# A change to a kernel

A Trainium2 kernel in Tile for eight cores. Each change is traced through the code before it is run; then its result is given, and at the end why.

## The inputs

From the reference program:

~~~python
D_MODEL = 1024
BATCH = 1
SEQ = 512
DEPTH = 1
GLA_HEADS = 4
GLA_DK = 128
GLA_DV = 128
GLA_RANK = 16
GLA_TAU = 16.0
GLA_CHUNK = 64
CONV_CH = D_MODEL // 2
CONV_K = 3
SWA_Q_HEADS = 8
SWA_KV_HEADS = 2
SWA_HEAD_DIM = 64
SWA_WINDOW = 128
D_FF = 2816
FFN_CONV_K = 3
N_BRANCH = 3
EPS = 1e-6
MIX_SIZES = (
    GLA_HEADS * GLA_DK,
    GLA_HEADS * GLA_DK,
    GLA_HEADS * GLA_DV,
    GLA_HEADS * GLA_DV,
    GLA_RANK,
    CONV_CH,
    CONV_CH,
    CONV_CH,
    SWA_Q_HEADS * SWA_HEAD_DIM,
    SWA_KV_HEADS * SWA_HEAD_DIM,
    SWA_KV_HEADS * SWA_HEAD_DIM,
    N_BRANCH * D_MODEL,
)
D_IN_TOTAL = sum(MIX_SIZES)
kernel_name = 'hybrid_gla_shortconv_swa_sink_block'
_drawn_inputs = setup_float32
def setup_float32(seed: int = 0) -> dict:
    key = jax.random.key(0)
    ks = jax.random.split(key, 17)
    f32 = jnp.float32
    def nrm(k, shape, scale):
        return jax.random.normal(k, shape, f32) * scale
    return {
        'x': nrm(ks[0], (BATCH, SEQ, D_MODEL), 1.0),
        'g_mix': 1.0 + nrm(ks[1], (DEPTH, D_MODEL), 0.02),
        'w_in': nrm(ks[2], (DEPTH, D_MODEL, D_IN_TOTAL), D_MODEL ** -0.5),
        'gla_w_alpha': nrm(ks[3], (DEPTH, GLA_RANK, GLA_HEADS * GLA_DK), GLA_RANK ** -0.5),
        'gla_b_alpha': nrm(ks[4], (DEPTH, GLA_HEADS * GLA_DK), 0.02),
        'gla_norm_g': 1.0 + nrm(ks[5], (DEPTH, GLA_HEADS * GLA_DV), 0.02),
        'conv_w': nrm(ks[6], (DEPTH, CONV_K, CONV_CH), CONV_K ** -0.5),
        'swa_sinks': nrm(ks[7], (DEPTH, SWA_Q_HEADS), 0.5),
        'w_gla_o': nrm(ks[8], (DEPTH, GLA_HEADS * GLA_DV, D_MODEL), (GLA_HEADS * GLA_DV) ** -0.5),
        'w_conv_o': nrm(ks[9], (DEPTH, CONV_CH, D_MODEL), CONV_CH ** -0.5),
        'w_swa_o': nrm(ks[10], (DEPTH, SWA_Q_HEADS * SWA_HEAD_DIM, D_MODEL), (SWA_Q_HEADS * SWA_HEAD_DIM) ** -0.5),
        'w_o': nrm(ks[11], (DEPTH, D_MODEL, D_MODEL), D_MODEL ** -0.5),
        'g_ffn': 1.0 + nrm(ks[12], (DEPTH, D_MODEL), 0.02),
        'w_up': nrm(ks[13], (DEPTH, D_MODEL, 2 * D_FF), D_MODEL ** -0.5),
        'ffn_conv_w': nrm(ks[14], (DEPTH, FFN_CONV_K, 2 * D_FF), FFN_CONV_K ** -0.5),
        'w_down': nrm(ks[15], (DEPTH, D_FF, D_MODEL), D_FF ** -0.5),
        'g_final': 1.0 + nrm(ks[16], (D_MODEL,), 0.02),
    }
def setup_float32(seed=0):
    import zlib
    import numpy as np
    out = dict(_drawn_inputs(seed))
    spreads = {}
    factors = {'gla_b_alpha': 8.0,
     'gla_norm_g': 8.0,
     'swa_sinks': 34.157,
     'g_ffn': 4.452,
     'g_final': 8.157}
    for name, (base, spread) in spreads.items():
        noise = np.random.default_rng([zlib.crc32(name.encode()), seed]).standard_normal(out[name].shape)
        drawn = base * np.exp(spread * noise) if base else spread * noise
        out[name] = __import__('jax').numpy.asarray(drawn.astype(out[name].dtype))
    for name, factor in factors.items():
        out[name] = (out[name] * factor).astype(out[name].dtype)
    return out
def setup_inputs():
    return {k: jnp.asarray(v).astype(jnp.bfloat16) for k, v in setup_float32(0).items()}
~~~

## The kernel

This version passes the check below. Parts that the changes do not touch are left out, as marked.

~~~python
import concourse.bass as bass
from concourse import mybir
from concourse.masks import make_identity
from concourse.kernels.custom_comms.mesh import (
    tile_mesh_allgather_device,
    tile_mesh_alltoall_device,
)
BF = mybir.dt.bfloat16
F32 = mybir.dt.float32
U8 = mybir.dt.uint8
A = mybir.AluOpType
F = mybir.ActivationFunctionType
X = mybir.AxisListType.X
G8 = [list(range(8))]
ALL = ("core_a", "core_b", "hbm")
EPS = 1e-6
OFF = dict(gq=0, gk=512, gv=1024, gr=1536, ga=2048, cx=2064, cb=2576, cc=3088,
           sq=3600, sk=4112, sv=4240, gt=4368)
def input_shard_spec():
    return {
        "w_gla_o": (None, None, ALL),
        "w_conv_o": (None, None, ALL),
        "w_swa_o": (None, None, ALL),
        "w_o": (None, None, ALL),
        "w_down": (None, ALL, None),
        "g_ffn": (None, ALL),
    }
def kernel(tc, ins, outs):
    nc = tc.nc
    V, S, P, T, D = nc.vector, nc.scalar, nc.gpsimd, nc.tensor, nc.sync
# ... lines 31 to 41 left out
    with tc.sbuf_pool(name="sb", bufs=1) as sb, tc.psum_pool(name="ps", bufs=1) as pp:
        def psum(name, bank, dt=F32):
            return pp.tile([128, 512 if dt == F32 else 1024], dt, name=name, tag=f"b{bank}", bufs=1)
        zi = [0]
        def zbank():
            zi[0] += 1
            return zi[0] % 2
        S.preload_act_table_set("natural_log_exp_and_others")
        grow = sb.tile([1, 1024], BF, name="grow")
        D.dma_start(grow[:], ins["g_mix"][0:1, :])
        xb = [sb.tile([128, 1024], BF, name=f"xb{b}", tag="xb", bufs=4) for b in range(4)]
        for b in range(4):
            D.dma_start(xb[b][:], x[b * 128:(b + 1) * 128, :])
        def load_w(name, off):
            t = sb.tile([128, 8, 128], BF, name="w_" + name)
            D.dma_start(t[:], w_in[:, :, bass.ds(off, 128)])
            return t
        row1 = sb.tile([1, 130], BF, name="row1")
        row5 = sb.tile([5, 128], BF, name="row5")
        frow = sb.tile([3, 2, 352], BF, name="frow")
        gfrow = sb.tile([1, 128], BF, name="gfrow")
        wskga = sb.tile([128, 8, 80], BF, name="wskga")
        D.dma_start(wskga[:, :, 0:64], w_in[:, :, bass.ds((j_d // 2) * 64 + OFF["sk"], 64)])
        D.dma_start(wskga[:, :, 64:80], w_in[:, :, OFF["ga"]:OFF["ga"] + 16])
        walpha = sb.tile([128, 128], BF, name="walpha")
# ... lines 67 to 73 left out
        wv = sb.tile([128, 8, 192], BF, name="wv")
# ... lines 75 to 80 left out
        wcc = load_w("cc", j_d * 128 + OFF["cc"])
        for i in range(2):
            D.dma_start(frow[:, i, :], ins["ffn_conv_w"][0][:, bass.ds(pd * 352 + i * 2816, 352)])
        wcb = load_w("cb", j_d * 128 + OFF["cb"])
        D.dma_start(gfrow[:], ins["g_final"][bass.ds(pd * 128, 128)].unsqueeze(0))
        wgt = [load_w(f"gt{i}", pd * 128 + (OFF["gt"] + 1024 * i)) for i in (2, 0, 1)]
        wbo = []
        for i, n in enumerate(("w_swa_o", "w_gla_o", "w_conv_o")):
            t = sb.tile([128, 4, 128], BF, name="t" + n)
            D.dma_start(t[:], ins[n][0].rearrange("(k p) n -> p k n", p=128))
            wbo.append(t)
        wo = sb.tile([128, 8, 128], BF, name="wo")
        D.dma_start(wo[:], ins["w_o"][0].rearrange("(k p) n -> p k n", p=128))
        wup = [sb.tile([128, 8, 352], BF, name=f"wup{i}") for i in range(2)]
        w_up = ins["w_up"][0].rearrange("(k p) n -> p k n", p=128)
        wdn = sb.tile([128, 3, 1024], BF, name="wdn")
        ones = sb.tile([128, 128], BF, name="ones")
        V.memset(ones[:], 1.0)
        eps = sb.tile([128, 1], F32, name="eps")
        P.memset(eps[:], EPS)
        ident = sb.tile([128, 128], BF, name="ident")
        make_identity(nc, ident[:])
        wz = sb.tile([128, 512], BF, name="wz")
        V.memset(wz[:], 0.0)
        identf = sb.tile([128, 128], F32, name="identf")
        make_identity(nc, identf[:])
        onesf = sb.tile([128, 128], F32, name="onesf")
        P.memset(onesf[:], 1.0)
        onec = sb.tile([128, 1], F32, name="onec")
        P.memset(onec[:], 1.0)
        tab = sb.tile([128, 8, 4], F32, name="tab")
        for c in range(8):
# ... lines 113 to 115 left out
            P.memset(tab[:, c, 2:3], float(c % 2))
            P.memset(tab[:, c, 3:4], -1e30 if c % 2 == 0 else 0.0)
        cst = sb.tile([128, 4], F32, name="cst")
        P.tensor_copy(cst[:], tab[:, bass.ds(pp_, 1), :].rearrange("p a b -> p (a b)"))
        def warm(n, bank=None):
            pw = psum("p_w", zbank() if bank is None else bank)
            for _ in range(n):
                T.matmul(pw[:], ident[:], wz[:], start=True, stop=True)
        gbc = sb.tile([128, 1024], BF, name="gbc")
        uT = sb.tile([128, 8, 514], BF, name="uT", tag="bB")
        P.memset(uT[:, :, 0:2], 0.0)
        ss = sb.tile([128, 4], F32, name="ss")
        rs = sb.tile([128, 4], F32, name="rs")
        sqj = sb.tile([128, 1024], BF, name="sqj")
        xg = [sb.tile([128, 1024], BF, name="xg", bufs=4) for _ in range(4)]
        tps = [psum("tp", 2 + b, BF) for b in range(4)]
        def rstd(b):
            S.activation(rs[:, b:b + 1], ss[:, b:b + 1], F.Ln, bias=eps[:], scale=1.0 / 1024)
            S.activation(rs[:, b:b + 1], rs[:, b:b + 1], F.Exp, scale=-0.5)
        def sq_a(b):
            S.activation(sqj[:], xb[b][:], F.Square, accum_out=ss[:, b:b + 1])
            rstd(b)
        def xgm(b):
            V.tensor_tensor(xg[b][:], xb[b][:], gbc[:], A.mult)
        def xgs(b):
            V.tensor_scalar(xg[b][:], xg[b][:], rs[:, b:b + 1], None, A.mult)
        def tpose(b):
            for k in range(8):
                T.transpose(tps[b][:, k * 128:(k + 1) * 128], xg[b][:, k * 128:(k + 1) * 128], ident[:])
        p_xs = psum("p_xs", 6, BF)
        xT = sb.tile([128, 512], F32, name="xT", tag="f2", bufs=7)
        def xtp(b):
            T.transpose(p_xs[:, b * 128:(b + 1) * 128], xb[b][:, bass.ds(pt * 128, 128)], ident[:])
        def cp(b, half):
            dst = uT[:, 4 * half:4 * half + 4, 2 + 128 * b:130 + 128 * b]
            src = tps[b][:, half * 512:half * 512 + 512].rearrange("p (k t) -> p k t", k=4)
            if half:
                S.activation(dst, src, F.Copy)
            else:
                V.tensor_copy(dst, src)
        def cp_v(b, half):
            V.tensor_copy(uT[:, 4 * half:4 * half + 4, 2 + 128 * b:130 + 128 * b],
                          tps[b][:, half * 512:half * 512 + 512].rearrange("p (k t) -> p k t", k=4))
        E = mybir.EngineType
        dist = sb.tile([128, 256], F32, name="dist")
        P.iota(dist[:], pattern=[[-1, 256]], base=128, channel_multiplier=1, allow_small_or_imprecise_dtypes=True)
        P.affine_select(out=dist[:], in_=dist[:], pattern=[[-1, 256]], compare_op=A.is_ge, fill=1e32, base=128, channel_multiplier=1)
        P.affine_select(out=dist[:], in_=dist[:], pattern=[[1, 256]], compare_op=A.is_ge, fill=1e32, base=-1, channel_multiplier=-1)
        bias = [sb.tile([128, 2, 256], F32, name=f"bias{i}") for i in range(2)]
# ... lines 165 to 168 left out
        amf = sb.tile([128, 128], BF, name="amf")
        P.memset(amf[:], 1.0)
        P.affine_select(out=amf[:], in_=amf[:], pattern=[[1, 128]], compare_op=A.is_ge, fill=0.0, base=0, channel_multiplier=-1)
        P.affine_select(out=amf[:, 64:128], in_=amf[:, 64:128], pattern=[[0, 64]], compare_op=A.is_ge, fill=0.0, base=-64, channel_multiplier=1)
        am = sb.tile([128, 2, 128], U8, name="am")
        P.tensor_copy(am[:, 0], amf[:])
        P.tensor_copy(am[:, 1], amf[:])
        NC = (128, 128, 96)
        def proj(w, rhs, m, n, name, bank):
            ps = psum(name, bank)
            for k in range(8):
                T.matmul(ps[0:m, 0:n], w[:, k, 0:m], rhs(k), start=(k == 0), stop=(k == 7))
            return ps
        r_all = lambda k: uT[:, k, 2:514]
        r_own = lambda k: uT[:, k, bass.ds(par_t * 256 + 2, 256)]
        r_cv = lambda k: uT[:, k, bass.ds(par_t * 256, 258)]
        sc1 = sb.tile([128, 3], F32, name="sc1")
        b_al, sink = sc1[:, 0:1], sc1[:, 1:3]
        sc5 = sb.tile([128, 5], F32, name="sc5")
        g_gla, cw, g_f = sc5[:, 0:1], sc5[:, 1:4], sc5[:, 4:5]
        fcw = sb.tile([128, 2, 3, 3], F32, name="fcw")
        gfin = sb.tile([128, 128], BF, name="gfin")
        gaT = sb.tile([128, 512], BF, name="gaT")
        skT = sb.tile([64, 640], BF, name="skT")
        sqT = [sb.tile([64, 256], BF, name=f"sqT{h}") for h in range(2)]
        lab = sb.tile([128, 512], F32, name="lab", tag="f2", bufs=7)
        lam = sb.tile([128, 512], F32, name="lam", tag="f2", bufs=7)
        cum = sb.tile([128, 8, 64], F32, name="cum", tag="f2", bufs=7)
        dev = sb.tile([128, 4, 64], F32, name="dev")
        E1, E2, E3 = (sb.tile([128, 256], F32, name=f"E{i}") for i in (1, 2, 3))
        b16 = sb.tile([128, 1], F32, name="b16")
        al = sb.tile([128, 4], F32, name="al")
        ke = sb.tile([128, 2, 256], BF, name="ke")
        qe = sb.tile([128, 256], BF, name="qe")
        mx, nm, den, es, rd = (sb.tile([128, 2, 2], F32, name=n) for n in ("mx", "nm", "den", "es", "rd"))
        vs = sb.tile([128, 5, 192], BF, name="vs")
        vsw = sb.tile([128, 3, 64], BF, name="vsw")
        kpT = sb.tile([128, 2, 128], BF, name="kpT")
        koT = [sb.tile([128, 2, 128], BF, name=f"koT{i}") for i in range(2)]
        at = sb.tile([128, 2, 128], BF, name="at")
        Tn = sb.tile([128, 4, 128], BF, name="Tn")
# ... lines 210 to 219 left out
        def gather(nm_, src):
            g = sb.tile([128, 8, 256], BF, name="g_" + nm_)
            tile_mesh_allgather_device(tc, g[:], src[:], "R p f -> S p R f", replica_groups=G8, stream=nm_)
            gath[nm_] = g
        lgs = [sb.tile([128, 2, 256], F32, name=f"lg{h}", tag="f2", bufs=7) for h in range(2)]
        prs = [sb.tile([128, 2, 256], BF, name=f"pr{h}") for h in range(2)]
        p_ss = {}
        def s_mm(h):
            p_ss[h] = psum("p_s", 6 + h)
            for i in range(2):
                T.matmul(p_ss[h][:, i * 256:(i + 1) * 256], sqT[h][:, i * 128:(i + 1) * 128],
                         skT[:, bass.ds(par_t * 256 + i * 128, 256)], start=True, stop=True)
        def s_lg(h, i):
            V.tensor_tensor_reduce(lgs[h][:, i], p_ss[h][:, i * 256:(i + 1) * 256], bias[h][:, i], 1.0, sink[:, h:h + 1],
                                   A.add, A.max, accum_out=mx[:, h, i:i + 1])
        def s_nm(h):
            V.tensor_scalar(nm[:, h, :], mx[:, h, :], -1.0, None, A.mult)
        def s_exp(h):
            S.activation(es[:, h, :], nm[:, h, :], F.Exp, bias=sink[:, h:h + 1])
            for i in range(2):
                S.activation(prs[h][:, i], lgs[h][:, i], F.Exp, bias=nm[:, h, i:i + 1], accum_out=den[:, h, i:i + 1])
        def s_den(h):
            V.tensor_tensor(den[:, h, :], den[:, h, :], es[:, h, :], A.add)
        def s_rd(h):
            V.reciprocal(rd[:, h, :], den[:, h, :])
        def s_sc(h, i):
            V.tensor_scalar(prs[h][:, i], prs[h][:, i], rd[:, h, i:i + 1], None, A.mult)
        def pt_mm(h):
            p_pt = psum("p_pt", 6 + h, BF)
            for i in range(2):
                for kb in range(2):
                    c0 = (i * 2 + kb) * 128
                    T.transpose(p_pt[:, c0:c0 + 128], prs[h][:, i, kb * 128:(kb + 1) * 128], ident[:])
            pT = sb.tile([128, 512], BF, name="pT", bufs=2)
            S.activation(pT[:], p_pt[:, 0:512], F.Copy)
            return pT
        def so_mm(h, pT):
            for i in range(2):
                for kb in range(2):
                    c0 = (i * 2 + kb) * 128
                    T.matmul(p_so[64 * h:64 * h + 64, i * 128:(i + 1) * 128], vsw[:, i + kb, :],
                             pT[:, c0:c0 + 128], start=(kb == 0), stop=(kb == 1))
        def v_mm(b, p_v):
            o = (b % 2) * 192
            for k in range(8):
                T.matmul(p_v[:, o:o + 192], uT[:, k, 2 + 128 * b:130 + 128 * b], wv[:, k, :], start=(k == 0), stop=(k == 7))
        def v_cp(b, p_v):
            S.activation(vs[:, 1 + b:3 + b, :], p_v[:, 0:384].rearrange("p (b d) -> p b d", b=2), F.Copy)
        v_own = lambda i: vs[:, bass.ds(par_t * 2 + (1 + i), 1), 0:128].rearrange("p a d -> p (a d)")
        def kt_mm(h):
            for b in (2 * h, 2 * h + 1):
                T.transpose(p_kt[:, b * 128:(b + 1) * 128], ke[:, b // 2, (b % 2) * 128:(b % 2) * 128 + 128], ident[:])
        def U_step(n):
            V.scalar_tensor_tensor(U[:, n + 1, :], U[:, n, :], al[:, n:n + 1], p_kv[:, 128 * n:128 * n + 128], A.mult, A.add)
        wg = {2: wgt[0], 0: wgt[1], 1: wgt[2]}
        NM = ("gl", "cv", "sw")
        th = {}
        def gates(hf):
            for n_, i in enumerate((2, 0, 1)):
                pg = proj(wg[i], lambda k: uT[:, k, 2 + hf * 256:258 + hf * 256], 128, 256, "p_g", (0, 6, 1)[n_])
                th[i, hf] = sb.tile([128, 256], BF, name=f"th{i}{hf}")
                S.activation(th[i, hf][:], pg[:, 0:256], F.Tanh, scale=0.5)
        h = sb.tile([128, 512], F32, name="h", tag="f2", bufs=7)
        ht = sb.tile([128, 4, 128], F32, name="ht", tag="f2", bufs=7)
        rb = sb.tile([128, 512], F32, name="rb", tag="f2", bufs=7)
        aT = sb.tile([128, 3, 512], BF, name="aT")
        es_ = [sb.tile([128, 2, 514], BF, name=f"e{c}") for c in range(3)]
# ... lines 287 to 289 left out
        def mix_y(hf, ii):
            for i in ii:
                for k in range(4):
                    T.matmul(pys[i][:, hf * 256:hf * 256 + 256], wbo[(1, 2, 0)[i]][:, k, :], gath[NM[i]][:, 2 * k + hf, :],
                             start=(k == 0), stop=(k == 3))
        def mix(hf):
            mg = None
            for n_, i in enumerate((2, 0, 1)):
                py = pys[i][:, hf * 256:hf * 256 + 256]
                m = sb.tile([128, 256], F32, name=f"mg{i}", bufs=2)
# ... lines 300 to 302 left out
                else:
                    mo = sb.tile([128, 256], F32 if n_ == 1 else BF, name=f"mgs{n_}", bufs=2)
                    V.tensor_tensor(mo[:], mg[:], m[:], A.add)
                    mg = mo
            mgs.append(mg)
            gm = sb.tile([128, 8, 256], BF, name=f"gm{hf}")
            tile_mesh_allgather_device(tc, gm[:], mg[:], "R p f -> S p R f", replica_groups=G8, stream=f"h{hf}")
            return gm
        def resid_mm(hf, gm):
            p_h = psum("p_h", 2)
            for k in range(8):
                T.matmul(p_h[:, 0:256], wo[:, k, :], gm[:, k, :], start=(k == 0), stop=(k == 7))
            c0 = slice(hf * 256, hf * 256 + 256)
            hp = sb.tile([128, 256], BF, name="hp", bufs=2)
            hsq = sb.tile([128, 256], BF, name="hsq", bufs=2)
            V.scalar_tensor_tensor(h[:, c0], p_h[:, 0:256], 0.5, xT[:, c0], A.mult, A.add)
            S.activation(hsq[:], h[:, c0], F.Square)
            V.tensor_scalar(hp[:], h[:, c0], g_f, None, A.mult)
            gh = sb.tile([128, 8, 256], BF, name=f"gh{hf}", tag=f"gh{hf}")
            tile_mesh_allgather_device(tc, gh[:], hp[:], "R p f -> S p R f", replica_groups=G8, stream=f"h{hf}")
            return hp, hsq, gh
        def resid_send(hf, hsq):
            p_hs = psum("p_hs", 5)
            for b in range(2):
                T.matmul(p_hs[:, b:b + 1], hsq[:, b * 128:(b + 1) * 128], ones[:, 0:1], start=True, stop=True)
            hl = sb.tile([128, 4], BF, name="hl", bufs=2)
            V.tensor_copy(hl[:, 0:2], p_hs[:, 0:2])
            V.tensor_tensor(hl[:, 2:4], p_hs[:, 0:2], hl[:, 0:2], A.subtract)
            gs = sb.tile([128, 8, 4], BF, name=f"gs{hf}")
            tile_mesh_allgather_device(tc, gs[:], hl[:], "R p f -> S p R f", replica_groups=G8, stream=f"s{hf}")
            return gs
        def htok(hf):
            p_ht = psum("p_ht", 5)
            for b in range(2):
                T.transpose(p_ht[:, b * 128:(b + 1) * 128], h[:, hf * 256 + b * 128:hf * 256 + (b + 1) * 128], identf[:])
            S.activation(ht[:, 2 * hf:2 * hf + 2, :].rearrange("p b d -> p (b d)"), p_ht[:, 0:256], F.Copy)
        def rsum(dst, g):
            V.reduce_sum(dst, g.rearrange("p r (c b) -> p b r c", c=2), axis=mybir.AxisListType.XY)
            S.activation(dst, dst, F.Ln, bias=eps[:], scale=1.0 / 1024)
            S.activation(dst, dst, F.Exp, scale=-0.5)
        def norm_a(hf, gh):
            hs = sb.tile([128, 2], F32, name="hs", bufs=2)
            rsum(hs[:], gh[:])
            dg = sb.tile([128, 2, 128], F32, name="dg", bufs=2)
            for b in range(2):
                V.tensor_scalar(dg[:, b], identf[:], hs[:, b:b + 1], None, A.mult)
            return dg
        def norm_b(hf, dg):
            p_rb = psum("p_rb", 5)
            T.matmul(p_rb[:, 0:256], onesf[:], dg[:].rearrange("p b t -> p (b t)"), start=True, stop=True)
            V.tensor_copy(rb[:, hf * 256:hf * 256 + 256], p_rb[:, 0:256])
        pus, tas, cvs, tgs = {}, {}, {}, {}
        def up_mm(hf, c, gh, i):
            n = NC[c]
            if i == 0:
                pus[hf, c] = psum("p_u", (0, 1, 6, 7, 3, 4)[3 * hf + c])
            pu = pus[hf, c]
            for k in range(8):
                T.matmul(pu[0:n, i * 256:i * 256 + 256], wup[i][:, k, c * 128:c * 128 + n], gh[:, k, 0:256], start=(k == 0), stop=(k == 7))
        def up_e(hf, c):
            t0, t1, n = hf * 256, hf * 256 + 256, NC[c]
            V.tensor_tensor(es_[c][0:n, :, 2 + t0:2 + t1], pus[hf, c][0:n, :].rearrange("p (i t) -> p i t", i=2),
                            rb[0:n, t0:t1].unsqueeze(1).broadcast_to([n, 2, 256]), A.mult)
        def up_tap(hf, c, i):
            t0, t1, n = hf * 256, hf * 256 + 256, NC[c]
            e = es_[c][:, i]
            ta = tas[hf, c, i] = sb.tile([128, 256], BF, name="ta", bufs=4)
            S.activation(ta[0:n, :], e[0:n, 1 + t0:1 + t1], F.Copy, scale=fcw[0:n, i, c, 1:2])
            tb = sb.tile([128, 256], BF, name="tb", bufs=4)
            if i and (hf or c):
                P.tensor_scalar(tb[0:n, :], e[0:n, t0:t1], fcw[0:n, i, c, 0:1], None, A.mult)
            else:
                S.activation(tb[0:n, :], e[0:n, t0:t1], F.Copy, scale=fcw[0:n, i, c, 0:1])
            P.tensor_tensor(ta[0:n, :], ta[0:n, :], tb[0:n, :], A.add)
        def up_ei(hf, c, i):
            t0, t1, n = hf * 256, hf * 256 + 256, NC[c]
            V.tensor_tensor(es_[c][0:n, i, 2 + t0:2 + t1], pus[hf, c][0:n, i * 256:i * 256 + 256], rb[0:n, t0:t1], A.mult)
        def up_tap_v(hf, c, i):
            t0, t1, n = hf * 256, hf * 256 + 256, NC[c]
            e = es_[c][:, i]
            ta = tas[hf, c, i] = sb.tile([128, 256], BF, name="ta", bufs=4)
            V.tensor_scalar(ta[0:n, :], e[0:n, t0:t1], fcw[0:n, i, c, 0:1], None, A.mult)
            V.scalar_tensor_tensor(ta[0:n, :], e[0:n, 1 + t0:1 + t1], fcw[0:n, i, c, 1:2], ta[0:n, :], A.mult, A.add)
        def up_cv(hf, c, i):
            t0, t1, n = hf * 256, hf * 256 + 256, NC[c]
            o = cvs[hf, c, i] = sb.tile([128, 256], BF, name=f"cvo{i}", bufs=4)
            V.scalar_tensor_tensor(o[0:n, :], es_[c][0:n, i, 2 + t0:2 + t1], fcw[0:n, i, c, 2:3], tas[hf, c, i][0:n, :], A.mult, A.add)
        def up_silu(hf, c):
            n = NC[c]
            tg = tgs[hf, c] = sb.tile([128, 256], BF, name="tg", bufs=3)
            S.activation(tg[0:n, :], cvs[hf, c, 0][0:n, :], F.Silu)
        def up_out(hf, c):
            t0, t1, n = hf * 256, hf * 256 + 256, NC[c]
            V.tensor_tensor(aT[0:n, c, t0:t1], tgs[hf, c][0:n, :], cvs[hf, c, 1][0:n, :], A.mult)
        pdns = {}
        def dn_mm(u, b, engines):
            for q in range(2):
                pdn = pdns[b, q] = psum("p_dn", ((2, 0), (1, 6), (2, 0), (1, 6))[b][q])
                for c in range(3):
                    n = NC[c]
                    T.matmul(pdn[:], aT[0:n, c, b * 128:b * 128 + 128], wdn[0:n, c, q * 512:(q + 1) * 512], start=(c == 0), stop=(c == 2))
                if engines is not None:
                    dn_cp(u, b, q, engines[q])
        def dn_cp(u, b, q, eng):
            src = pdns[b, q][:].rearrange("p (s d) -> p s d", s=4)
            dst = part_of[u][:, 4 * q:4 * q + 4, b - units[u][0], :]
            if eng is V:
                V.tensor_copy(dst, src)
            else:
                S.activation(dst, src, F.Copy)
        def dn_send(u):
            rq = sb.tile([128, 8, 128 * len(units[u])], BF, name=f"rq{u}")
            tile_mesh_alltoall_device(tc, rq[:], part_of[u].rearrange("p s b d -> p s (b d)"), replica_groups=G8, stream=f"t{u}")
            return rq
        def final_send(u, blocks, rq):
            nb, b0 = len(blocks), blocks[0]
            n = 128 * nb
            p_r = psum("p_r", (7, 3, 4)[u])
            for r in range(8):
                T.matmul(p_r[:, 0:n], ident[:], rq[:, r, :], start=(r == 0), stop=(r == 7))
            h2 = sb.tile([128, nb, 128], F32, name=f"h2{u}")
            V.tensor_tensor(h2[:], p_r[:, 0:n].rearrange("p (b d) -> p b d", b=nb), ht[:, b0:b0 + nb, :], A.add)
            fp = sb.tile([128, n + 2 * nb], BF, name=f"fp{u}")
            fs = sb.tile([128, nb], F32, name=f"fs{u}")
            fj = sb.tile([128, 128], BF, name="fj")
            for b in range(nb):
                S.activation(fj[:], h2[:, b], F.Square, accum_out=fs[:, b:b + 1])
            V.tensor_tensor(fp[:, 0:n].rearrange("p (b d) -> p b d", b=nb), h2[:], gfin[:].unsqueeze(1).broadcast_to([128, nb, 128]), A.mult)
            V.tensor_copy(fp[:, n:n + nb], fs[:])
            V.tensor_tensor(fp[:, n + nb:n + 2 * nb], fs[:], fp[:, n:n + nb], A.subtract)
            gz = sb.tile([128, 8, n + 2 * nb], BF, name=f"gz{u}", tag=("gh0", "gh1", "gz2")[u])
            tile_mesh_allgather_device(tc, gz[:], fp[:], "R p f -> S p R f", replica_groups=G8, stream=f"t{u}")
            return gz
        def final_out(u, blocks, gz):
            nb = len(blocks)
            fr = sb.tile([128, nb], F32, name=f"fr{u}")
            rsum(fr[:], gz[:, :, 128 * nb:130 * nb])
            for i, b in enumerate(blocks):
                ot = sb.tile([128, 1024], BF, name="ot", tag="xb", bufs=4)
                V.tensor_scalar(ot[:].rearrange("p (r d) -> p r d", r=8), gz[:, :, i * 128:(i + 1) * 128], fr[:, i:i + 1], None, A.mult)
                D.dma_start(out[b * 128:(b + 1) * 128, :], ot[:])
        parts = sb.tile([128, 2, 8, 2, 128], BF, name="parts", tag="bB")
        flat = parts[:].rearrange("p h s b d -> p (h s b d)")
        units = [(0, 1), (2,), (3,)]
        part_of = [flat[:, 0:2048].rearrange("p (s b d) -> p s b d", s=8, b=2),
                   flat[:, 2048:3072].rearrange("p (s b d) -> p s b d", s=8, b=1),
                   flat[:, 3072:4096].rearrange("p (s b d) -> p s b d", s=8, b=1)]
        with tc.manual_schedule(engines={E.PE, E.Activation, E.DVE}):
            pgb = [psum("p_gb", (7, 0)[i]) for i in range(2)]
            for i in range(2):
                T.matmul(pgb[i][:], ones[0:1, :], grow[:, i * 512:(i + 1) * 512], start=True, stop=True)
            S.activation(gbc[:, 0:512], pgb[0][:], F.Copy)
            V.tensor_copy(gbc[:, 512:1024], pgb[1][:])
            warm(6)
            xgm(0)
            sq_a(0)
            xgm(1)
            xgs(0)
            sq_a(1)
            tpose(0)
            xtp(0)
            warm(3)
            xgm(2)
            cp(0, 0)
            cp_v(0, 1)
            xgs(1)
            sq_a(2)
            tpose(1)
            xtp(1)
            warm(3)
            xgm(3)
            cp(1, 0)
            cp_v(1, 1)
            xgs(2)
            tpose(2)
            xtp(2)
            warm(3)
            sq_a(3)
            cp(2, 0)
            cp(2, 1)
            xgs(3)
            tpose(3)
            xtp(3)
            cp(3, 0)
            cp(3, 1)
            p_sk = proj(wskga, r_all, 80, 512, "p_sk", 0)
            p_c = psum("p_c", 7)
            T.matmul(p_c[:, 0:1], row1[0:1, 0:128], ones[0:1, 0:1], start=True, stop=True)
            T.matmul(p_c[:, 1:3], ones[0:1, :], row1[0:1, 128:130], start=True, stop=True)
            V.tensor_copy(xT[:], p_xs[:, 0:512])
            V.tensor_copy(sc1[:], p_c[:, 0:3])
            S.activation(gaT[64:80, :], p_sk[64:80, :], F.Copy)
            V.tensor_copy(skT[:, 128:640], p_sk[0:64, :])
            p_sq = proj(wsq, r_own, 128, 256, "p_sq", 1)
            for hh in range(2):
                S.activation(sqT[hh][:], p_sq[64 * hh:64 * hh + 64, 0:256], F.Copy, scale=0.125)
            p_la = psum("p_la", 2)
            T.matmul(p_la[:], walpha[64:80, :], gaT[64:80, :], start=True, stop=True)
            S.activation(lab[:], p_la[:], F.Abs, bias=b_al)
            V.tensor_scalar(lam[:], p_la[:], b_al, 0.0, A.add, A.min)
            S.activation(lab[:], lab[:], F.Exp, scale=-1.0)
            S.activation(lab[:], lab[:], F.Ln, bias=onec[:])
# ... lines 505 to 557 left out
            U = sb.tile([128, 4, 128], F32, name="U", tag="f2", bufs=7)
# ... lines 559 to 566 left out
            s_sc(1, 1)
            p_at = psum("p_at", 3)
            for i in range(2):
                T.matmul(p_at[:, i * 128:(i + 1) * 128], ke[:, 1, i * 128:(i + 1) * 128],
                         qe[:, i * 128:(i + 1) * 128], start=True, stop=True)
            V.copy_predicated(at[:], am[:], p_at[:, 0:256].rearrange("p (b i) -> p b i", b=2))
            p_gr = proj(wgr, r_own, 128, 256, "p_gr", 5)
            grc = sb.tile([128, 256], F32, name="grc")
            V.tensor_scalar(grc[:], p_gr[:, 0:256], -80.0, None, A.max)
            p_cx = proj(wcx, r_cv, 128, 258, "p_cx", 0)
            cxs = sb.tile([128, 258], BF, name="cxs")
            S.activation(cxs[:], p_cx[:, 0:258], F.Copy)
            pT1 = pt_mm(1)
            sgr = sb.tile([128, 256], F32, name="sgr")
            S.activation(sgr[:], grc[:], F.Exp, scale=-1.0)
            S.activation(sgr[:], sgr[:], F.Ln, bias=onec[:])
            S.activation(sgr[:], sgr[:], F.Exp, scale=-1.0)
            P.tensor_tensor(sgr[:], sgr[:], grc[:], A.mult)
            p_so = psum("p_so", 3)
            so_mm(0, pT0)
            p_o = psum("p_o", 2)
            for i in range(2):
                T.matmul(p_o[:, i * 128:(i + 1) * 128], v_own(i), at[:, i, :], start=True, stop=False)
                for c in range(2):
                    s0 = i * 128 + c * 64
                    T.matmul(p_o[:, s0:s0 + 64], Tn[:, 2 * i + c, :], qe[:, s0:s0 + 64], start=False, stop=(c == 1))
            osq = sb.tile([128, 256], BF, name="osq")
            S.activation(osq[:], p_o[:, 0:256], F.Square)
            p_c2 = psum("p_c2", 6)
            T.matmul(p_c2[:, 0:5], row5[0:5, :], ident[0:5, 0:5], start=True, stop=True)
            for i in range(2):
                for c in range(3):
                    o = 8 + (i * 3 + c) * 3
                    T.matmul(p_c2[0:NC[c], o:o + 3], frow[0:3, i, c * 128:c * 128 + NC[c]], ident[0:3, 0:3], start=True, stop=True)
            T.matmul(p_c2[:, 128:256], ones[0:1, :], gfrow[0:1, :], start=True, stop=True)
            p_cc = proj(wcc, r_cv, 128, 258, "p_cc", 1)
            ca = sb.tile([128, 258], F32, name="ca")
            V.tensor_tensor(ca[:], p_cc[:, 0:258], cxs[:], A.mult)
            so_mm(1, pT1)
            o_sw = sb.tile([128, 256], BF, name="o_sw")
            S.activation(o_sw[:], p_so[:, 0:256], F.Copy)
            gather("sw", o_sw)
            V.tensor_copy(sc5[:], p_c2[:, 0:5])
            fc2 = lambda n, c0, c1: p_c2[0:n, 8:26].rearrange("p (i c k) -> p i c k", i=2, c=3)[:, :, c0:c1]
            V.tensor_copy(fcw[:, :, 0:2], fc2(128, 0, 2))
            V.tensor_copy(fcw[0:96, :, 2:3], fc2(96, 2, 3))
            V.tensor_copy(gfin[:], p_c2[:, 128:256])
            p_ms = psum("p_ms", 4)
            T.matmul(p_ms[:, 0:256], ones[:], osq[:], start=True, stop=True)
            og = sb.tile([128, 256], F32, name="og")
            V.scalar_tensor_tensor(og[:], p_o[:, 0:256], g_gla, sgr[:], A.mult, A.mult)
            orr = sb.tile([128, 256], F32, name="orr")
            S.activation(orr[:], p_ms[:, 0:256], F.Ln, bias=eps[:], scale=1.0 / 128)
            S.activation(orr[:], orr[:], F.Exp, scale=-0.5)
            o_gl = sb.tile([128, 256], BF, name="o_gl")
            V.tensor_tensor(o_gl[:], og[:], orr[:], A.mult)
            gather("gl", o_gl)
            p_cb = proj(wcb, r_own, 128, 256, "p_cb", 5)
            cy = sb.tile([128, 256], F32, name="cy")
            S.activation(cy[:], ca[:, 2:258], F.Copy, scale=cw[:, 2:3])
            S.preload_act_table_set("silu_and_others")
            V.scalar_tensor_tensor(cy[:], ca[:, 1:257], cw[:, 1:2], cy[:], A.mult, A.add)
            V.scalar_tensor_tensor(cy[:], ca[:, 0:256], cw[:, 0:1], cy[:], A.mult, A.add)
            o_cv = sb.tile([128, 256], BF, name="o_cv")
            V.tensor_tensor(o_cv[:], p_cb[:, 0:256], cy[:], A.mult)
            gather("cv", o_cv)
            V.tensor_copy(wup[0][0:1, 0, 0:1], o_cv[0:1, 0:1])
            D.dma_start(wup[0][:], w_up[:, :, bass.ds(pd * 352, 352)])
            gates(0)
            pys = {2: psum("p_y", 7), 0: psum("p_y", 4), 1: psum("p_y", 3)}
            mix_y(0, (2, 0, 1))
            gm0 = mix(0)
            V.tensor_copy(wup[1][0:1, 0, 0:1], mgs[0][0:1, 0:1])
            D.dma_start(wup[1][:], w_up[:, :, bass.ds(pd * 352 + 2816, 352)])
            gates(1)
            S.preload_act_table_set("natural_log_exp_and_others")
            hq = resid_mm(0, gm0)
            mix_y(1, (2, 0))
            gh0, gs0 = hq[2], resid_send(0, hq[1])
            mix_y(1, (1,))
            gm1 = mix(1)
            htok(0)
            up_mm(0, 0, gh0, 0)
            dg = norm_a(0, gs0)
            up_mm(0, 0, gh0, 1)
            norm_b(0, dg)
            up_e(0, 0)
            up_tap(0, 0, 0)
            hq = resid_mm(1, gm1)
            up_tap(0, 0, 1)
            up_mm(0, 1, gh0, 0)
            gh1, gs1 = hq[2], resid_send(1, hq[1])
            V.tensor_copy(wdn[0:1, :, 0:1], hq[0][0:1, 0:3].unsqueeze(2))
            D.dma_start(wdn[:, 0:2, :], ins["w_down"][0][0:256, :].rearrange("(k p) n -> p k n", p=128))
            D.dma_start(wdn[0:96, 2, :], ins["w_down"][0][256:352, :])
            up_mm(0, 1, gh0, 1)
            up_cv(0, 0, 0)
            htok(1)
# ... lines 665 to 667 left out
            for i in range(2):
                up_mm(0, 2, gh0, i)
            dg = norm_a(1, gs1)
            S.preload_act_table_set("silu_and_others")
            up_cv(0, 1, 0)
            up_silu(0, 0)
            up_tap(0, 1, 1)
            up_e(0, 2)
            norm_b(1, dg)
            up_out(0, 0)
            up_silu(0, 1)
            for i in range(2):
                up_mm(1, 0, gh1, i)
            up_tap(0, 2, 0)
            up_tap(0, 2, 1)
            up_cv(0, 1, 1)
            up_out(0, 1)
            up_e(1, 0)
            up_tap(1, 0, 0)
# ... lines 687 to 689 left out
            up_tap(1, 0, 1)
            up_out(0, 2)
            for i in range(2):
                up_mm(1, 1, gh1, i)
            up_e(1, 1)
            up_cv(1, 0, 0)
            up_cv(1, 0, 1)
            up_tap(1, 1, 0)
            up_silu(1, 0)
            up_tap(1, 1, 1)
            up_out(1, 0)
            dn_mm(0, 0, None)
            up_mm(1, 2, gh1, 0)
            dn_cp(0, 0, 0, S)
            up_cv(1, 1, 0)
            up_cv(1, 1, 1)
            up_silu(1, 1)
            up_ei(1, 2, 0)
            up_mm(1, 2, gh1, 1)
            up_tap(1, 2, 0)
            dn_cp(0, 0, 1, V)
            up_out(1, 1)
            up_ei(1, 2, 1)
            up_tap_v(1, 2, 1)
            up_cv(1, 2, 0)
            up_silu(1, 2)
            up_cv(1, 2, 1)
            up_out(1, 2)
            dn_mm(0, 1, (S, V))
            rq0 = dn_send(0)
            S.preload_act_table_set("natural_log_exp_and_others")
            dn_mm(1, 2, (V, S))
            rq1 = dn_send(1)
            dn_mm(2, 3, (V, S))
            rq2 = dn_send(2)
            gz0 = final_send(0, units[0], rq0)
            gz1 = final_send(1, units[1], rq1)
            gz2 = final_send(2, units[2], rq2)
            final_out(0, units[0], gz0)
            final_out(1, units[1], gz1)
            final_out(2, units[2], gz2)
~~~

## The check

Each version is built for the chip and then run in the instruction-level simulator with its race detector on. The run must end, and the outputs must be finite and agree with the reference within bounds. A version can fail by a data race, a semaphore race, a deadlock, NaN or inf, wrong values, a read of memory that it has not written, or a refusal by the build. The simulator fills memory that was never written with NaN and refuses most reads of bytes that still belong to an earlier tile. Tile gives a tile its slot at its first write; tiles of one tag take their slots in the order in which the code first writes them, while other ready work may be reordered; a deadlock over slots is found when the kernel is built.

## Change 1, to the kernel above

~~~diff
--- before.py
+++ after.py
@@ -98,6 +98,8 @@
         V.memset(ones[:], 1.0)
         eps = sb.tile([128, 1], F32, name="eps")
         P.memset(eps[:], EPS)
+        mhalf = sb.tile([128, 2], F32, name="mhalf")
+        P.memset(mhalf[:], -0.5)
         ident = sb.tile([128, 128], BF, name="ident")
         make_identity(nc, ident[:])
         wz = sb.tile([128, 512], BF, name="wz")
@@ -129,12 +131,11 @@
         sqj = sb.tile([128, 1024], BF, name="sqj")
         xg = [sb.tile([128, 1024], BF, name="xg", bufs=4) for _ in range(4)]
         tps = [psum("tp", 2 + b, BF) for b in range(4)]
+        def sq_a(b):
+            S.activation(sqj[:], xb[b][:], F.Square, scale=1.0 / 32, accum_out=ss[:, b:b + 1])
         def rstd(b):
-            S.activation(rs[:, b:b + 1], ss[:, b:b + 1], F.Ln, bias=eps[:], scale=1.0 / 1024)
-            S.activation(rs[:, b:b + 1], rs[:, b:b + 1], F.Exp, scale=-0.5)
-        def sq_a(b):
-            S.activation(sqj[:], xb[b][:], F.Square, accum_out=ss[:, b:b + 1])
-            rstd(b)
+            P.tensor_scalar(ss[:, b:b + 1], ss[:, b:b + 1], EPS, None, A.add)
+            P.tensor_tensor(rs[:, b:b + 1], ss[:, b:b + 1], mhalf[:, 0:1], A.pow)
         def xgm(b):
             V.tensor_tensor(xg[b][:], xb[b][:], gbc[:], A.mult)
         def xgs(b):
@@ -316,7 +317,7 @@
             hp = sb.tile([128, 256], BF, name="hp", bufs=2)
             hsq = sb.tile([128, 256], BF, name="hsq", bufs=2)
             V.scalar_tensor_tensor(h[:, c0], p_h[:, 0:256], 0.5, xT[:, c0], A.mult, A.add)
-            S.activation(hsq[:], h[:, c0], F.Square)
+            S.activation(hsq[:], h[:, c0], F.Square, scale=1.0 / 32)
             V.tensor_scalar(hp[:], h[:, c0], g_f, None, A.mult)
             gh = sb.tile([128, 8, 256], BF, name=f"gh{hf}", tag=f"gh{hf}")
             tile_mesh_allgather_device(tc, gh[:], hp[:], "R p f -> S p R f", replica_groups=G8, stream=f"h{hf}")
@@ -326,8 +327,7 @@
             for b in range(2):
                 T.matmul(p_hs[:, b:b + 1], hsq[:, b * 128:(b + 1) * 128], ones[:, 0:1], start=True, stop=True)
             hl = sb.tile([128, 4], BF, name="hl", bufs=2)
-            V.tensor_copy(hl[:, 0:2], p_hs[:, 0:2])
-            V.tensor_tensor(hl[:, 2:4], p_hs[:, 0:2], hl[:, 0:2], A.subtract)
+            V.tensor_scalar(hl[:].bitcast(F32), p_hs[:, 0:2], EPS / 8, None, A.add)
             gs = sb.tile([128, 8, 4], BF, name=f"gs{hf}")
             tile_mesh_allgather_device(tc, gs[:], hl[:], "R p f -> S p R f", replica_groups=G8, stream=f"s{hf}")
             return gs
@@ -337,9 +337,8 @@
                 T.transpose(p_ht[:, b * 128:(b + 1) * 128], h[:, hf * 256 + b * 128:hf * 256 + (b + 1) * 128], identf[:])
             S.activation(ht[:, 2 * hf:2 * hf + 2, :].rearrange("p b d -> p (b d)"), p_ht[:, 0:256], F.Copy)
         def rsum(dst, g):
-            V.reduce_sum(dst, g.rearrange("p r (c b) -> p b r c", c=2), axis=mybir.AxisListType.XY)
-            S.activation(dst, dst, F.Ln, bias=eps[:], scale=1.0 / 1024)
-            S.activation(dst, dst, F.Exp, scale=-0.5)
+            V.reduce_sum(dst, g.bitcast(F32).rearrange("p r b -> p b r"), axis=X)
+            P.tensor_tensor(dst, dst, mhalf[:, 0:dst.shape[-1]], A.pow)
         def norm_a(hf, gh):
             hs = sb.tile([128, 2], F32, name="hs", bufs=2)
             rsum(hs[:], gh[:])
@@ -356,9 +355,11 @@
             n = NC[c]
             if i == 0:
                 pus[hf, c] = psum("p_u", (0, 1, 6, 7, 3, 4)[3 * hf + c])
-            pu = pus[hf, c]
+            if (hf, c, i) == (1, 2, 1):
+                pus["last"] = psum("p_u", 5)
+            pu, o = (pus["last"], 0) if (hf, c, i) == (1, 2, 1) else (pus[hf, c], i * 256)
             for k in range(8):
-                T.matmul(pu[0:n, i * 256:i * 256 + 256], wup[i][:, k, c * 128:c * 128 + n], gh[:, k, 0:256], start=(k == 0), stop=(k == 7))
+                T.matmul(pu[0:n, o:o + 256], wup[i][:, k, c * 128:c * 128 + n], gh[:, k, 0:256], start=(k == 0), stop=(k == 7))
         def up_e(hf, c):
             t0, t1, n = hf * 256, hf * 256 + 256, NC[c]
             V.tensor_tensor(es_[c][0:n, :, 2 + t0:2 + t1], pus[hf, c][0:n, :].rearrange("p (i t) -> p i t", i=2),
@@ -376,7 +377,7 @@
             P.tensor_tensor(ta[0:n, :], ta[0:n, :], tb[0:n, :], A.add)
         def up_ei(hf, c, i):
             t0, t1, n = hf * 256, hf * 256 + 256, NC[c]
-            V.tensor_tensor(es_[c][0:n, i, 2 + t0:2 + t1], pus[hf, c][0:n, i * 256:i * 256 + 256], rb[0:n, t0:t1], A.mult)
+            V.tensor_tensor(es_[c][0:n, i, 2 + t0:2 + t1], (pus["last"] if i else pus[hf, c])[0:n, 0:256], rb[0:n, t0:t1], A.mult)
         def up_tap_v(hf, c, i):
             t0, t1, n = hf * 256, hf * 256 + 256, NC[c]
             e = es_[c][:, i]
@@ -423,13 +424,12 @@
             h2 = sb.tile([128, nb, 128], F32, name=f"h2{u}")
             V.tensor_tensor(h2[:], p_r[:, 0:n].rearrange("p (b d) -> p b d", b=nb), ht[:, b0:b0 + nb, :], A.add)
             fp = sb.tile([128, n + 2 * nb], BF, name=f"fp{u}")
-            fs = sb.tile([128, nb], F32, name=f"fs{u}")
+            fs = fp[:, n:n + 2 * nb].bitcast(F32)
             fj = sb.tile([128, 128], BF, name="fj")
             for b in range(nb):
-                S.activation(fj[:], h2[:, b], F.Square, accum_out=fs[:, b:b + 1])
+                S.activation(fj[:], h2[:, b], F.Square, scale=1.0 / 32, accum_out=fs[:, b:b + 1])
             V.tensor_tensor(fp[:, 0:n].rearrange("p (b d) -> p b d", b=nb), h2[:], gfin[:].unsqueeze(1).broadcast_to([128, nb, 128]), A.mult)
-            V.tensor_copy(fp[:, n:n + nb], fs[:])
-            V.tensor_tensor(fp[:, n + nb:n + 2 * nb], fs[:], fp[:, n:n + nb], A.subtract)
+            V.tensor_scalar(fs, fs, EPS / 8, None, A.add)
             gz = sb.tile([128, 8, n + 2 * nb], BF, name=f"gz{u}", tag=("gh0", "gh1", "gz2")[u])
             tile_mesh_allgather_device(tc, gz[:], fp[:], "R p f -> S p R f", replica_groups=G8, stream=f"t{u}")
             return gz
@@ -451,38 +451,41 @@
             pgb = [psum("p_gb", (7, 0)[i]) for i in range(2)]
             for i in range(2):
                 T.matmul(pgb[i][:], ones[0:1, :], grow[:, i * 512:(i + 1) * 512], start=True, stop=True)
-            S.activation(gbc[:, 0:512], pgb[0][:], F.Copy)
-            V.tensor_copy(gbc[:, 512:1024], pgb[1][:])
-            warm(6)
+            for i in range(2):
+                V.tensor_copy(gbc[:, i * 512:i * 512 + 512], pgb[i][:])
+            for b in range(4):
+                sq_a(b)
+            warm(5)
             xgm(0)
-            sq_a(0)
+            rstd(0)
             xgm(1)
             xgs(0)
-            sq_a(1)
+            rstd(1)
+            xgm(3)
             tpose(0)
             xtp(0)
-            warm(3)
-            xgm(2)
-            cp(0, 0)
-            cp_v(0, 1)
+            warm(2)
             xgs(1)
-            sq_a(2)
             tpose(1)
             xtp(1)
-            warm(3)
-            xgm(3)
+            warm(2)
+            cp(0, 0)
+            xgm(2)
+            rstd(2)
             cp(1, 0)
-            cp_v(1, 1)
             xgs(2)
             tpose(2)
             xtp(2)
-            warm(3)
-            sq_a(3)
+            warm(2)
+            cp(0, 1)
+            rstd(3)
+            xgs(3)
+            cp(1, 1)
+            tpose(3)
+            xtp(3)
+            warm(1)
             cp(2, 0)
             cp(2, 1)
-            xgs(3)
-            tpose(3)
-            xtp(3)
             cp(3, 0)
             cp(3, 1)
             p_sk = proj(wskga, r_all, 80, 512, "p_sk", 0)
@@ -582,8 +585,6 @@
             S.activation(sgr[:], sgr[:], F.Ln, bias=onec[:])
             S.activation(sgr[:], sgr[:], F.Exp, scale=-1.0)
             P.tensor_tensor(sgr[:], sgr[:], grc[:], A.mult)
-            p_so = psum("p_so", 3)
-            so_mm(0, pT0)
             p_o = psum("p_o", 2)
             for i in range(2):
                 T.matmul(p_o[:, i * 128:(i + 1) * 128], v_own(i), at[:, i, :], start=True, stop=False)
@@ -592,6 +593,12 @@
                     T.matmul(p_o[:, s0:s0 + 64], Tn[:, 2 * i + c, :], qe[:, s0:s0 + 64], start=False, stop=(c == 1))
             osq = sb.tile([128, 256], BF, name="osq")
             S.activation(osq[:], p_o[:, 0:256], F.Square)
+            p_so = psum("p_so", 3)
+            so_mm(0, pT0)
+            so_mm(1, pT1)
+            o_sw = sb.tile([128, 256], BF, name="o_sw")
+            S.activation(o_sw[:], p_so[:, 0:256], F.Copy)
+            gather("sw", o_sw)
             p_c2 = psum("p_c2", 6)
             T.matmul(p_c2[:, 0:5], row5[0:5, :], ident[0:5, 0:5], start=True, stop=True)
             for i in range(2):
@@ -599,20 +606,9 @@
                     o = 8 + (i * 3 + c) * 3
                     T.matmul(p_c2[0:NC[c], o:o + 3], frow[0:3, i, c * 128:c * 128 + NC[c]], ident[0:3, 0:3], start=True, stop=True)
             T.matmul(p_c2[:, 128:256], ones[0:1, :], gfrow[0:1, :], start=True, stop=True)
-            p_cc = proj(wcc, r_cv, 128, 258, "p_cc", 1)
-            ca = sb.tile([128, 258], F32, name="ca")
-            V.tensor_tensor(ca[:], p_cc[:, 0:258], cxs[:], A.mult)
-            so_mm(1, pT1)
-            o_sw = sb.tile([128, 256], BF, name="o_sw")
-            S.activation(o_sw[:], p_so[:, 0:256], F.Copy)
-            gather("sw", o_sw)
-            V.tensor_copy(sc5[:], p_c2[:, 0:5])
-            fc2 = lambda n, c0, c1: p_c2[0:n, 8:26].rearrange("p (i c k) -> p i c k", i=2, c=3)[:, :, c0:c1]
-            V.tensor_copy(fcw[:, :, 0:2], fc2(128, 0, 2))
-            V.tensor_copy(fcw[0:96, :, 2:3], fc2(96, 2, 3))
-            V.tensor_copy(gfin[:], p_c2[:, 128:256])
             p_ms = psum("p_ms", 4)
             T.matmul(p_ms[:, 0:256], ones[:], osq[:], start=True, stop=True)
+            V.tensor_copy(sc5[:], p_c2[:, 0:5])
             og = sb.tile([128, 256], F32, name="og")
             V.scalar_tensor_tensor(og[:], p_o[:, 0:256], g_gla, sgr[:], A.mult, A.mult)
             orr = sb.tile([128, 256], F32, name="orr")
@@ -621,6 +617,13 @@
             o_gl = sb.tile([128, 256], BF, name="o_gl")
             V.tensor_tensor(o_gl[:], og[:], orr[:], A.mult)
             gather("gl", o_gl)
+            fc2 = lambda n, c0, c1: p_c2[0:n, 8:26].rearrange("p (i c k) -> p i c k", i=2, c=3)[:, :, c0:c1]
+            V.tensor_copy(fcw[:, :, 0:2], fc2(128, 0, 2))
+            V.tensor_copy(fcw[0:96, :, 2:3], fc2(96, 2, 3))
+            V.tensor_copy(gfin[:], p_c2[:, 128:256])
+            p_cc = proj(wcc, r_cv, 128, 258, "p_cc", 1)
+            ca = sb.tile([128, 258], F32, name="ca")
+            V.tensor_tensor(ca[:], p_cc[:, 0:258], cxs[:], A.mult)
             p_cb = proj(wcb, r_own, 128, 256, "p_cb", 5)
             cy = sb.tile([128, 256], F32, name="cy")
             S.activation(cy[:], ca[:, 2:258], F.Copy, scale=cw[:, 2:3])
@@ -639,7 +642,6 @@
             V.tensor_copy(wup[1][0:1, 0, 0:1], mgs[0][0:1, 0:1])
             D.dma_start(wup[1][:], w_up[:, :, bass.ds(pd * 352 + 2816, 352)])
             gates(1)
-            S.preload_act_table_set("natural_log_exp_and_others")
             hq = resid_mm(0, gm0)
             mix_y(1, (2, 0))
             gh0, gs0 = hq[2], resid_send(0, hq[1])
@@ -668,7 +670,6 @@
             for i in range(2):
                 up_mm(0, 2, gh0, i)
             dg = norm_a(1, gs1)
-            S.preload_act_table_set("silu_and_others")
             up_cv(0, 1, 0)
             up_silu(0, 0)
             up_tap(0, 1, 1)
@@ -698,33 +699,30 @@
             up_silu(1, 0)
             up_tap(1, 1, 1)
             up_out(1, 0)
-            dn_mm(0, 0, None)
             up_mm(1, 2, gh1, 0)
-            dn_cp(0, 0, 0, S)
+            up_mm(1, 2, gh1, 1)
             up_cv(1, 1, 0)
+            up_ei(1, 2, 0)
             up_cv(1, 1, 1)
             up_silu(1, 1)
-            up_ei(1, 2, 0)
-            up_mm(1, 2, gh1, 1)
             up_tap(1, 2, 0)
-            dn_cp(0, 0, 1, V)
-            up_out(1, 1)
             up_ei(1, 2, 1)
             up_tap_v(1, 2, 1)
+            up_out(1, 1)
+            dn_mm(0, 0, (S, S))
             up_cv(1, 2, 0)
             up_silu(1, 2)
             up_cv(1, 2, 1)
             up_out(1, 2)
             dn_mm(0, 1, (S, V))
             rq0 = dn_send(0)
-            S.preload_act_table_set("natural_log_exp_and_others")
             dn_mm(1, 2, (V, S))
             rq1 = dn_send(1)
+            gz0 = final_send(0, units[0], rq0)
             dn_mm(2, 3, (V, S))
             rq2 = dn_send(2)
-            gz0 = final_send(0, units[0], rq0)
             gz1 = final_send(1, units[1], rq1)
+            final_out(0, units[0], gz0)
             gz2 = final_send(2, units[2], rq2)
-            final_out(0, units[0], gz0)
             final_out(1, units[1], gz1)
             final_out(2, units[2], gz2)
~~~

### Trace

1. The hunks, in order.
   - `mhalf` is a new F32 [128,2] tile set to -0.5.
   - `sq_a` scales by 1/32. `rstd` moves to GpSimd as an add and a `pow`.
   - `hsq` is scaled by 1/32. `hl` holds two F32 words instead of two bf16 pairs. `rsum` reads F32 words and applies `pow`.
   - `up_mm(1,2,·,1)` writes `pus["last"]` in bank 5, and `up_ei` follows it.
   - `fs` becomes an F32 view of the tail of `fp`.
   - The opening schedule is reordered. `so_mm`, `p_cc` and the `p_c2` copies move. Three table preloads go.
   - The tail is reordered, with `dn_mm(0, 0, (S, S))` whole and `final_send(0)` earlier.

2. Statistics. The old form was rsqrt(sum/1024 + EPS). In the new form, `scale=1.0 / 32` inside the square gives x²/1024, summed by `accum_out` into F32 `ss`. GpSimd then adds EPS and raises to -0.5, which is the same value. Across cores, each of 8 adds `EPS / 8`, so the sum adds EPS once. Scaling by a power of two does not change the relative rounding of bf16 `hsq`.

3. Operands of `pow`. All operands are SBUF F32: `rs`, `ss` and `mhalf` are [128,1]. In `rsum`, `dst` is [128,2] or [128,1], and `mhalf[:, 0:dst.shape[-1]]` matches both. GpSimd touches no PSUM here. `P.memset(mhalf[:], -0.5)` stands before every use. The Trainium skill does not list which ALU operations GpSimd takes, so legality of `pow` stays a small open risk.

4. Are the bitcast views aligned and shaped right? `hl` is 4 bf16, hence 2 F32 words, and `p_hs[:, 0:2]` has 2 columns. In `fp`, n is 256 or 128, so the view starts at byte 512 or 256, a multiple of 4, as the Trainium skill's SBUF alignment rule asks. `gz` rows are 260 or 130 bf16, that is 520 or 260 bytes, so each of the 8 rows starts on 4 bytes. The slice `128 * nb:130 * nb` holds 2·nb bf16, thus nb words. `gs` is [128,8,4], giving [128,8,2]. Reducing `"p r b -> p b r"` over r gives one sum per block.

5. Who writes the tail of `fp` before the gather? For u=0, `S.activation(... accum_out=fs[:, b:b + 1])` fills words 0 and 1. Then `V.tensor_scalar(fs, fs, EPS / 8, ...)` rewrites both. The product writes columns 0 to n. All n+2nb columns are written.

6. Do raw F32 halves travelling as bf16 produce trouble? The low half of an F32 word can carry an all-ones bf16 exponent, about one word in 256. The gather is a copy with bf16 on both sides, and no compute instruction reads these bytes as bf16: `final_out` reads only columns up to 128·nb, and `rsum` reads F32. The value stays intact if the copy moves bytes; a finiteness test placed on the copied bf16 data would object. The printed lines show no arithmetic on them, so this remains a risk and not a finding.

7. Opening schedule.
   - V: two `gbc` copies, xgm0, xgm1, xgs0, xgm3, xgs1, cp(0,0), xgm2, cp(1,0), xgs2, xgs3, cp(2,0), cp(3,0).
   - S: four `sq_a`, then cp(0,1), cp(1,1), cp(2,1), cp(3,1).
   - PE: tpose 0, 1, 2, 3 with `warm` between them.

   `xgs(0)` needs `rs` column 0 from GpSimd, which needs `sq_a(0)` and nothing later. `cp(0,0)` needs `tpose(0)`, already possible after `xgs(0)`. `xgs(3)` needs `rstd(3)` and xgm3, both earlier. No edge points backward. `xg` has four slots for four tiles, so writing 3 before 2 costs nothing.

8. Banks there. `warm` is called five times, taking banks 1, 0, 1, 0, 1. Bank 0 holds `pgb[1]` until V copies it, before `xgm(0)`, and that copy waits on no warm matmul. `p_sk` then takes 0 and `p_sq` takes 1. Can cp(0,0) on V and cp(0,1) on S collide on bank 2? They touch one tile, and Tile serialises two engines on one bank within a tensor.

9. Middle. `p_so` shares bank 3 with `p_at`; its reader, `copy_predicated`, precedes on V, and the now earlier `p_o` matmuls need `at` anyway. `so_mm(0)` and `so_mm(1)` write quadrants 0–1 and 2–3, and each start/stop pair finishes before the next start in that half. `pT` has two buffers for `pT0` and `pT1`. `sc5` is copied before `og` reads `g_gla`. `fcw` and `gfin` are written before the up taps and `final_send`. `ca` still follows `cxs`, and the `p_c2` copies release bank 6 before `gates(0)` takes it. Lines around `Tn` are left out.

10. Preloads. After the silu set is loaded, the printed S functions are Tanh, Copy, Square and Silu; `rsum` no longer calls Ln or Exp. The last Ln/Exp for `orr` precede `preload_act_table_set("silu_and_others")`. Part of `mix` is left out.

11. Bank 5 for `pus["last"]`. The preceding tile of the tag is `p_rb` from `norm_b(1, dg)`, read by a V copy long before; no tile of the tag follows. `pus[1,2]`, bank 4, is written only in columns 0:256 and read only there by `up_ei(1, 2, 0)`. `up_ei(1, 2, 1)` reads `pus["last"]` columns 0:256, all written for 96 rows.

12. Tail order. `dn_mm(0, 0, (S, S))` uses banks 2 and 0, last held by `p_h` and `pus[0,0]`, both already read. On S, `up_tap(1,2,0)` precedes the copies and depends on `up_ei(1,2,0)`, earlier on V. The `ta` slots (four) reuse those of (1,0,·), already consumed by `up_cv`. `parts` reuses the `uT` slot, whose readers end with `gates(1)`.

13. Does `final_send(0)` ahead of `dn_mm(2, 3)` deadlock across cores? It waits for `rq0`, which needs only every core's `dn_send(0)`, earlier everywhere. `final_out(0)` before `final_send(2)` waits for `gz0`, which needs every core's `final_send(0)`, also earlier. `p_r` banks 7, 3 and 4 are free after `up_e(1,0)`, `up_e(1,1)` and `up_ei(1,2,0)`.

14. `gz0` reuses `gh0`: could a faster core write while a slower one still reads `gh0`? Its `fp` requires `rq0` from all cores, hence every core's `aT` for half 0 and all its `gh0` matmuls. `gz1` over `gh1` closes likewise through `rq1`.

15. No certain fault was found. The riskiest new access is the F32 statistics sent through the bf16 gather; `g.bitcast(F32)` in `rsum` closes it, reading back the same words. The remaining doubts are `pow` on GpSimd and a finiteness test on copies. The forecast is that the version passes.

Verdict before the run: it passes the check (chance of passing: 77 in 100).

### Result

The version produced NaN or inf.

~~~text
concourse.bass_interp.WorkerFailure: Worker process crashed during simulation: 2 (exit code 1), 8 (exit code 1)
Worker 2 raised bass_rust.NonfiniteError: hl_826 has 2 nan elements, 0.390625%
(The other workers' errors are in this exception's `raised`, and on stderr.)
~~~

## Trying a fix

Step 6 names it. hl_826 has 512 bf16 elements, so 2 NaN are 0.390625%: two halves of F32 words read as bf16 by the gather. Sender and receiver must be F32 tiles; an F32 view of finite bf16 pairs stays finite, so fp and gz become F32 too.

~~~diff
--- before.py
+++ after.py
@@ -327,7 +327,7 @@
             for b in range(2):
                 T.matmul(p_hs[:, b:b + 1], hsq[:, b * 128:(b + 1) * 128], ones[:, 0:1], start=True, stop=True)
-            hl = sb.tile([128, 4], BF, name="hl", bufs=2)
-            V.tensor_scalar(hl[:].bitcast(F32), p_hs[:, 0:2], EPS / 8, None, A.add)
-            gs = sb.tile([128, 8, 4], BF, name=f"gs{hf}")
+            hl = sb.tile([128, 2], F32, name="hl", bufs=2)
+            V.tensor_scalar(hl[:], p_hs[:, 0:2], EPS / 8, None, A.add)
+            gs = sb.tile([128, 8, 2], F32, name=f"gs{hf}")
             tile_mesh_allgather_device(tc, gs[:], hl[:], "R p f -> S p R f", replica_groups=G8, stream=f"s{hf}")
             return gs
@@ -338,5 +338,5 @@
             S.activation(ht[:, 2 * hf:2 * hf + 2, :].rearrange("p b d -> p (b d)"), p_ht[:, 0:256], F.Copy)
         def rsum(dst, g):
-            V.reduce_sum(dst, g.bitcast(F32).rearrange("p r b -> p b r"), axis=X)
+            V.reduce_sum(dst, g.rearrange("p r b -> p b r"), axis=X)
             P.tensor_tensor(dst, dst, mhalf[:, 0:dst.shape[-1]], A.pow)
         def norm_a(hf, gh):
@@ -424,12 +424,12 @@
             h2 = sb.tile([128, nb, 128], F32, name=f"h2{u}")
             V.tensor_tensor(h2[:], p_r[:, 0:n].rearrange("p (b d) -> p b d", b=nb), ht[:, b0:b0 + nb, :], A.add)
-            fp = sb.tile([128, n + 2 * nb], BF, name=f"fp{u}")
-            fs = fp[:, n:n + 2 * nb].bitcast(F32)
+            fp = sb.tile([128, 65 * nb], F32, name=f"fp{u}")
+            fs = fp[:, 64 * nb:65 * nb]
             fj = sb.tile([128, 128], BF, name="fj")
             for b in range(nb):
                 S.activation(fj[:], h2[:, b], F.Square, scale=1.0 / 32, accum_out=fs[:, b:b + 1])
-            V.tensor_tensor(fp[:, 0:n].rearrange("p (b d) -> p b d", b=nb), h2[:], gfin[:].unsqueeze(1).broadcast_to([128, nb, 128]), A.mult)
+            V.tensor_tensor(fp[:, 0:64 * nb].bitcast(BF).rearrange("p (b d) -> p b d", b=nb), h2[:], gfin[:].unsqueeze(1).broadcast_to([128, nb, 128]), A.mult)
             V.tensor_scalar(fs, fs, EPS / 8, None, A.add)
-            gz = sb.tile([128, 8, n + 2 * nb], BF, name=f"gz{u}", tag=("gh0", "gh1", "gz2")[u])
+            gz = sb.tile([128, 8, 65 * nb], F32, name=f"gz{u}", tag=("gh0", "gh1", "gz2")[u])
             tile_mesh_allgather_device(tc, gz[:], fp[:], "R p f -> S p R f", replica_groups=G8, stream=f"t{u}")
             return gz
@@ -437,8 +437,8 @@
             nb = len(blocks)
             fr = sb.tile([128, nb], F32, name=f"fr{u}")
-            rsum(fr[:], gz[:, :, 128 * nb:130 * nb])
+            rsum(fr[:], gz[:, :, 64 * nb:65 * nb])
             for i, b in enumerate(blocks):
                 ot = sb.tile([128, 1024], BF, name="ot", tag="xb", bufs=4)
-                V.tensor_scalar(ot[:].rearrange("p (r d) -> p r d", r=8), gz[:, :, i * 128:(i + 1) * 128], fr[:, i:i + 1], None, A.mult)
+                V.tensor_scalar(ot[:].rearrange("p (r d) -> p r d", r=8), gz[:, :, i * 64:(i + 1) * 64].bitcast(BF), fr[:, i:i + 1], None, A.mult)
                 D.dma_start(out[b * 128:(b + 1) * 128, :], ot[:])
         parts = sb.tile([128, 2, 8, 2, 128], BF, name="parts", tag="bB")
~~~

The gathers now see only finite F32 values: statistics are F32 sums, and a word made of two bf16 products takes its exponent from the finite upper half. Byte counts are unchanged, 8 per row of hl and 520 or 260 of fp, so slots keep their size. New risks are the bitcast to bf16 and the F32 gathers. A fault later in the tail, never reached by the first run, could also show. Chance of passing: 82 in 100.

The patched version passed the check.

The pass bears out that bf16-typed F32 words drew the objection. "read as bf16 by the gather" is not shown: the message leaves write or read open. "must be F32 tiles" is too strong: the first kernel passed with two bf16 values per sum. The bytes are unchanged, so only the check goes quiet; the patched version was not run on a chip. The `fp` and `gz` hunks were not tested alone.

## Why change 1 failed

The rule is that a finiteness test reads data by its bf16 type, whatever was packed in; whether it goes by tile or by operand, the runs do not tell. Before the change, `hl` and `fp` held a rounded sum and its remainder, each a real bf16 value and finite.

On a chip only the checker objects: the gather has bf16 on both sides, so nothing casts, and `rsum` reads the words back as F32.

The trace in hindsight. Step 6 met the cause and dropped it. It computed "about one word in 256", then filed "a finiteness test placed on the copied bf16 data would object" as "a risk and not a finding". What was not done was to multiply: `hl` carries 256 words per core and half, so over two halves and eight cores some 16 such words are expected, and near certainty follows if the test reads them as bf16. The declaration `hl = sb.tile([128, 4], BF, ...)`, the F32 write, the gather of `hl[:]` as bf16 and a check that fails on NaN or inf were all printed. Step 15 then let `g.bitcast(F32)` close it, which answers value correctness only and not finiteness as bf16. Step 4 asked of the views only alignment and shape. Step 6's arithmetic itself is right. The trace's other doubt, `pow` on GpSimd, stands unchanged in the patched version, so the check accepted it.

To carry over. When a change packs F32 words into a tile declared bf16, count the low halves and expect about one in 256 to read as NaN or inf to a checker that reads them as bf16; declare the carrier F32 and view the narrower data through the bitcast, or send bf16 parts that are each finite, as the first kernel did.
